# A change to a kernel

A Trainium2 kernel in Tile for eight cores. Each change is traced through the code before it is run; then its result is given, and at the end why.

## The inputs

From the reference program:

~~~python
D_MODEL = 1024
BATCH = 1
SEQ = 1024
DEPTH = 2
EPS = 1e-6
N_EVEN = (DEPTH + 1) // 2
N_ODD = DEPTH // 2
CONV_WIDTH = D_MODEL // 2
CONV_KERNEL = 31
MLSTM_HEADS = 4
MLSTM_HEAD_DIM = (D_MODEL // 2) // MLSTM_HEADS
MLSTM_WIDTH = MLSTM_HEADS * MLSTM_HEAD_DIM
MLSTM_QK_CONV = 4
MLSTM_CHUNK = 64
EVEN_IN = 2 * CONV_WIDTH + 4 * MLSTM_WIDTH + 2 * MLSTM_HEADS
GLA_HEADS = 4
GLA_KEY_DIM = (D_MODEL // 2) // GLA_HEADS
GLA_VAL_DIM = D_MODEL // GLA_HEADS
GLA_KW = GLA_HEADS * GLA_KEY_DIM
GLA_VW = GLA_HEADS * GLA_VAL_DIM
GLA_GATE_RANK = 16
GLA_TAU = 16.0
GLA_CHUNK = 64
ODD_IN = 2 * GLA_KW + 2 * GLA_VW + GLA_GATE_RANK
FFN_HIDDEN = -(-8 * D_MODEL // (3 * 256)) * 256
kernel_name = "hybrid_conv_mlstm_gla_trunk"
~~~

The reference program's inputs, by name, type and shape, before any split over the cores:

~~~text
x: bfloat16 [1, 1024, 1024]
mix_norm_g: bfloat16 [2, 1024]
ffn_norm_g: bfloat16 [2, 1024]
ffn_w1: bfloat16 [2, 1024, 2816]
ffn_w3: bfloat16 [2, 1024, 2816]
ffn_w2: bfloat16 [2, 2816, 1024]
ev_w_in: bfloat16 [1, 1024, 3080]
ev_conv_w: bfloat16 [1, 31, 512]
ev_conv_b: bfloat16 [1, 512]
ev_ln_g: bfloat16 [1, 512]
ev_ln_b: bfloat16 [1, 512]
ev_qk_conv_w: bfloat16 [1, 4, 1024]
ev_qk_conv_b: bfloat16 [1, 1024]
ev_gate_b: bfloat16 [1, 8]
ev_head_g: bfloat16 [1, 512]
ev_w_out: bfloat16 [1, 1024, 1024]
od_w_in: bfloat16 [1, 1024, 3088]
od_gate_w2: bfloat16 [1, 16, 512]
od_gate_b: bfloat16 [1, 512]
od_head_g: bfloat16 [1, 1024]
od_w_out: bfloat16 [1, 1024, 1024]
final_norm_g: bfloat16 [1024]
~~~

## The kernel

This version passes the check below. Parts that the changes do not touch are left out, as marked.

~~~python
import math
import concourse.bass as bass
from concourse import mybir
from concourse import masks
from concourse.libnrt import PhysicalAddress, logical_to_physical_core_id
from concourse.kernels.custom_comms.subchip_allgather import get_dma_mask_from_physical
F32 = mybir.dt.float32
BF = mybir.dt.bfloat16
U8 = mybir.dt.uint8
ACT = mybir.ActivationFunctionType
OP = mybir.AluOpType
AX = mybir.AxisListType
ET = mybir.EngineType
P = 128
T = 1024
D = 1024
HID = 2816
NH = HID // 128
EPS = 1e-6
GROUP = [list(range(8))]
NA = 7
NX = 4
NB = 7
NC = NH // 2
GP = [(0, 4), (4, 8), (8, NC)]
def input_shard_spec():
    eight = ("core_a", "core_b", "hbm")
    return {
        "ev_conv_w": (None, None, eight),
        "ev_conv_b": (None, eight),
    }
def kernel(tc, ins, outs):
    with tc.manual_schedule(engines={ET.SP, ET.PE, ET.Activation, ET.DVE, ET.Pool}):
        body(tc, ins, outs)
def body(tc, ins, outs):
# ... lines 36 to 47 left out
    def ps(shape, dt=F32):
        return psp.tile(shape, dt, tag="ps", name="ps")
    x = ins["x"][0]
    SYNC = mybir.DependencyInfo(mybir.DependencyClass.Sync, mybir.DependencyReason.DATA)
    def phys(arm, r):
        node = arm.node_id_4
        return logical_to_physical_core_id(arm.logical - arm.logical % 8 + r, node, trn_type="TRN2")
    class Exchanges:
        def __init__(self, outs, n=None):
            self.cm = tc.collective(replica_groups=GROUP, shared_outs=outs, sems=n or len(outs))
            self.cc = self.cm.__enter__()
            self.n = 0
        def sem(self):
            self.n += 1
            return self.cc.sems[self.n - 1]
        def send(self, out, in_, **kind):
            recv = self.sem()
            inc = self.cc.remote_dma_broadcast_einops(out, in_, remote_sem=recv, **kind)
            self.cc.wait_inc(recv, inc, acquire=[out])
            return self.cc.last_trigger
        def pair(self, out, in_):
            recv = self.sem()
            for arm in tc.SwitchCoreId([ET.Pool]):
                rank = arm.logical % 8
                count = 0
                for r in (rank ^ 1, rank):
                    pa = PhysicalAddress.from_phys(phys(arm, r), node_id=arm.node_id_4)
                    mask = get_dma_mask_from_physical(arm.pa.phys, pa.phys)
                    count += bin(mask).count("1")
                    self.cc.remote_dma(out[:, rank % 2], in_, remote_sem=recv, pid=pa.pnc, routing_id=pa.rid, dma_engine_mask=mask)
                assert count == 32
            return lambda: self.cc.wait_inc(recv, 32, acquire=[out])
        def p2p(self, sends, sources, acquire):
            recv = self.sem()
            want = set()
            for arm in tc.SwitchCoreId([ET.Pool]):
                rank = arm.logical % 8
                for r, out, in_ in sends(rank):
                    pa = PhysicalAddress.from_phys(phys(arm, r), node_id=arm.node_id_4)
                    mask = get_dma_mask_from_physical(arm.pa.phys, pa.phys)
                    self.cc.remote_dma(out, in_, remote_sem=recv, pid=pa.pnc, routing_id=pa.rid, dma_engine_mask=mask)
                want.add(sum(bin(get_dma_mask_from_physical(phys(arm, q), phys(arm, rank))).count("1") for q in sources(rank)))
            (count,) = want
            return lambda: self.cc.wait_inc(recv, count, acquire=acquire)
        def close(self):
            self.cm.__exit__(None, None, None)
    A2A = dict(rearrange="R p S c -> S p R c")
    AG = dict(repeat="R p c -> S p R c")
    gate = [None]
    def load(out, in_):
        d = nc.sync.dma_start(out=out, in_=in_)
        if gate[0] is not None:
            tc.add_manual_dep(d.ins, gate[0].ins.name, SYNC, reason="loads behind the exchange")
            gate[0] = None
        return d
    xt = act.tile([P, 8, D], BF, name="xt", tag="xt")
# ... lines 104 to 107 left out
    prA = const.tile([32, P], BF, name="prA")
# ... lines 109 to 114 left out
    w1 = act.tile([P, 8, 386], BF, name="w1")
# ... lines 116 to 122 left out
    gbr = const.tile([1, 2], BF, name="gbr")
    load(gbr[0:1, 0:1], ins["ev_gate_b"][0:1, bass.ds(hd, 1)])
    load(gbr[0:1, 1:2], ins["ev_gate_b"][0:1, bass.ds(hd + 4, 1)])
    zeros = const.tile([P, 512], BF, name="zeros")
    nc.gpsimd.memset(zeros[:], 0.0)
    ident = const.tile([P, P], BF, name="ident")
    masks.make_identity(nc, ident[:])
    prB = const.tile([64, P], BF, name="prB")
    nc.gpsimd.memset(prB[:], 0.0)
    for ph in range(2):
        nc.gpsimd.dma_start(out=prB[1 - ph : 32 - ph, 64 * ph : 64 * ph + 64], in_=ins["ev_conv_w"][0])
    for ph in range(2):
        nc.gpsimd.dma_start(out=prB[32:33, 64 * ph : 64 * ph + 64], in_=ins["ev_conv_b"][:, :])
    load(w1[:, :, 128:192], wi[:, :, bass.ds(pid * 64, 64)])
    load(w1[:, :, 192:256], wi[:, :, bass.ds(pid * 64 + 512, 64)])
# ... lines 138 to 143 left out
    xo = keep.tile([P, D], BF, name="xo")
    load(xo[:], x[bass.ds(pid * P, P), :])
    def bcast(ap1d, n, name):
        t = keep.tile([P, n], BF, name=name)
        load(t[:], ap1d.partition_broadcast(P))
        return t
    hg1 = bcast(ins["ev_head_g"][0, bass.ds(pid * 64, 64)], 64, "hg1")
    gw2 = const.tile([17, P], BF, name="gw2")
# ... lines 152 to 154 left out
    wo1 = [keep.tile([P, 4, D], BF, name="wo1%d" % i, tag=("wo", "wob")[i]) for i in range(2)]
# ... lines 156 to 158 left out
    class Pieces:
# ... lines 160 to 174 left out
        def load(self, pool, count, tag):
            for _ in range(count):
                i = len(self.tiles)
                if i >= len(self.src):
                    return
                ap, shape = self.src[i]
                t = pool.tile(shape, BF, name="w%d" % i, tag=tag)
                load(t[:], ap)
                self.tiles.append(t)
        def load_x(self, count):
            if self.t4 is None:
                self.t4 = xp.tile([P, NX, 2048], BF, name="wx", tag="xT")
            t4 = self.t4
            for j in range(self.nx, self.nx + count):
                ap, shape = self.src[len(self.tiles)]
                t = t4[:, j, 0 : shape[1] * shape[2]].rearrange("p (a b) -> p a b", b=shape[2])
                load(t, ap)
                self.tiles.append(t)
            self.nx += count
    ff0 = Pieces(0)
    ff0.load(ffw, 2, "ffw")
    mhalf = const.tile([P, 8], F32, name="mhalf")
    nc.gpsimd.memset(mhalf[:], -0.5)
    eps_t = const.tile([P, 1], F32, name="eps_t")
    nc.gpsimd.memset(eps_t[:], EPS)
    lnb = const.tile([P, 1], F32, name="lnb")
    nc.gpsimd.memset(lnb[:], -0.5 * math.log(128.0))
    ones1 = const.tile([1, P], BF, name="ones1")
    nc.gpsimd.memset(ones1[:], 1.0)
    id2 = const.tile([P, 64], BF, name="id2")
    nc.gpsimd.tensor_tensor(out=id2[:], in0=ident[:, 0:64], in1=ident[:, 64:128], op=OP.add)
    ident32 = const.tile([P, P], F32, name="ident32")
    nc.gpsimd.tensor_copy(ident32[:], ident[:])
    tri = const.tile([P, P], F32, name="tri")
    nc.gpsimd.memset(tri[:], 1.0)
    nc.gpsimd.affine_select(out=tri[:], in_=tri[:], compare_op=OP.is_ge, fill=0.0, base=0, pattern=[[1, P]], channel_multiplier=-1)
    ones = const.tile([P, P], F32, name="ones")
    nc.gpsimd.memset(ones[:], 1.0)
    big = const.tile([P, P], F32, name="big")
    nc.gpsimd.memset(big[:], 0.0)
    nc.gpsimd.affine_select(out=big[:], in_=big[:], compare_op=OP.is_ge, fill=1e30, base=0, pattern=[[1, P]], channel_multiplier=-1)
    def pow_rs(t):
        nc.gpsimd.tensor_tensor(out=t, in0=t, in1=mhalf[:, 0 : t.shape[1]], op=OP.pow)
    def split(hi, lo, src):
        nc.vector.tensor_copy(hi, src)
        nc.vector.tensor_tensor(out=lo, in0=src, in1=hi, op=OP.subtract)
    def bcast_rows(pr, hi, lo, n):
        for i in range(n):
            nc.tensor.matmul(pr[:, 128 * i : 128 * i + 128], lhsT=hi[:, i : i + 1].to_broadcast([P, P]), rhs=ident[:], start=True, stop=False)
            nc.tensor.matmul(pr[:, 128 * i : 128 * i + 128], lhsT=lo[:, i : i + 1].to_broadcast([P, P]), rhs=ident[:], start=False, stop=True)
    xT = xp.tile([P, 8, T], BF, name="xT", tag="xT")
    st8 = act.tile([P, 8], F32, name="st8")
    rs8 = act.tile([P, 8], F32, name="rs8")
    rsh = act.tile([P, 8], BF, name="rsh")
    rsl = act.tile([P, 8], BF, name="rsl")
    rsr = act.tile([P, T], F32, name="rsr", tag="rsr")
    vx = act.tile([P, 8, 130], BF, name="vx")
    nc.gpsimd.memset(vx[:, :, 64:65], 1.0)
    tog = vx[:, :, 65:129]
    gt = act.tile([P, 8, 2], F32, name="gt")
    ust = act.tile([P, 15 + 512], BF, name="ust")
    nc.gpsimd.memset(ust[:, 0:15], 0.0)
    zq = act.tile([P, T + 3], BF, name="zq")
    nc.gpsimd.memset(zq[:, 0:3], 0.0)
    qo = act.tile([P, T], BF, name="qo")
    qk = act.tile([P, 2, T], BF, name="qk")
    rcc = act.tile([P, 8, 64], BF, name="rcc")
    rch = act.tile([P, 8, 66], BF, name="rch")
    def pair_tiles(name):
        fTo = keep.tile([P, 8, 128], BF, name="fTo" + name, tag="fTo")
        XS = keep.tile([P, 2, 512], F32, name="XS" + name, tag="XS")
        RS = keep.tile([P, 3], F32, name="RS" + name, tag="RS")
        return fTo, XS, RS
    pair0 = pair_tiles("0")
    ex1 = Exchanges([qk[:], rcc[:], rch[:]] + [t[:] for t in pair0], 5)
    def front(i):
        pt = ps([P, 8, 128], BF)
        for k in range(8):
            nc.tensor.transpose(pt[:, k, :], xt[:, i, 128 * k : 128 * k + 128], ident[:])
        nc.vector.tensor_copy(xT[:, :, 128 * i : 128 * i + 128], pt[:])
        junk = work.tile([P, D], BF, name="junk", tag="junk", bufs=1)
        nc.scalar.activation(out=junk[:], in_=xt[:, i, :], func=ACT.Square, scale=float(D ** -0.5), accum_out=st8[:, i : i + 1])
    def rs_half(hf):
        s = slice(4 * hf, 4 * hf + 4)
        nc.gpsimd.tensor_scalar(out=rs8[:, s], in0=st8[:, s], scalar1=EPS, scalar2=None, op0=OP.add)
        pow_rs(rs8[:, s])
        split(rsh[:, s], rsl[:, s], rs8[:, s])
    def rsr_half(hf):
        s = slice(4 * hf, 4 * hf + 4)
        pr = ps([P, 512])
        bcast_rows(pr, rsh[:, s], rsl[:, s], 4)
        return pr
    def rsr_out(hf, pr):
        nc.vector.tensor_copy(rsr[:, 512 * hf : 512 * hf + 512], pr[:])
    def fold(eng, a, b):
        if eng is nc.vector:
            for k in range(8):
                eng.tensor_scalar(out=w1[:, k, a:b], in0=w1[:, k, a:b], scalar1=gcol[:, k : k + 1], scalar2=None, op0=OP.mult)
        else:
            eng.tensor_tensor(out=w1[:, :, a:b], in0=w1[:, :, a:b], in1=gcol[:, 0:8].unsqueeze(2).to_broadcast([P, 8, b - a]), op=OP.mult)
    def vog_mm(i2):
        pv = ps([P, 2, 256])
        for ii in range(2):
            i = 2 * i2 + ii
            for k in range(8):
                nc.tensor.matmul(pv[:, ii, 0:130], lhsT=xT[:, k, 128 * i : 128 * i + 128], rhs=w1[:, k, 256:386], start=(k == 0), stop=(k == 7))
        return pv
    def vog_out(i2, pv):
        s = slice(2 * i2, 2 * i2 + 2)
        r = rs8[:, s].unsqueeze(2)
        nc.vector.tensor_tensor(out=gt[:, s, :], in0=pv[:, :, 128:130], in1=r.to_broadcast([P, 2, 2]), op=OP.mult)
        nc.vector.tensor_tensor(
            out=vx[:, s, :].rearrange("p a (two c) -> p a two c", two=2)[:, :, :, 0:64],
            in0=pv[:, :, 0:128].rearrange("p a (two c) -> p a two c", two=2),
            in1=r.unsqueeze(3).to_broadcast([P, 2, 2, 64]),
            op=OP.mult,
        )
    def conv_mm(hf, ks=range(8), pc=None):
        pc = pc or ps([P, 512])
        for k in ks:
            nc.tensor.matmul(pc[:], lhsT=w1[:, k, 128:256], rhs=xT[:, k, 512 * hf : 512 * hf + 512], start=(k == 0), stop=(k == 7))
        return pc
    def conv_in(hf, pc):
        cz = act.tile([P, 512], F32, name="cz", tag="cz", bufs=2)
        nc.vector.tensor_tensor(out=cz[:], in0=pc[:], in1=rsr[:, 512 * hf : 512 * hf + 512], op=OP.mult)
        return cz
    def conv_th(cz):
        th = act.tile([64, 512], BF, name="th", tag="th", bufs=2)
        nc.scalar.activation(out=th[:], in_=cz[64:128, :], func=ACT.Tanh, scale=0.5)
        return cz, th
    def conv_u(hf, cz, th):
        for ph in range(2):
            nc.vector.scalar_tensor_tensor(
                out=ust[64 * ph : 64 * ph + 64, 15 + 256 * hf : 271 + 256 * hf],
                in0=th[:].rearrange("p (t two) -> p t two", two=2)[:, :, ph],
                scalar=1.0,
                in1=cz[0:64, :].rearrange("p (t two) -> p t two", two=2)[:, :, ph],
                op0=OP.add,
                op1=OP.mult,
            )
    def qk_mm(hf, ks=range(8), pq=None):
        pq = pq or ps([P, 512])
        for k in ks:
            nc.tensor.matmul(pq[:], lhsT=w1[:, k, 0:128], rhs=xT[:, k, 512 * hf : 512 * hf + 512], start=(k == 0), stop=(k == 7))
        return pq
    def qk_in(hf, pq):
        nc.vector.tensor_tensor(out=zq[:, 3 + 512 * hf : 515 + 512 * hf], in0=pq[:], in1=rsr[:, 512 * hf : 512 * hf + 512], op=OP.mult)
    def qk_conv(hf):
        pq = ps([P, 512])
        for j in range(4):
            nc.tensor.matmul(pq[:], lhsT=qd[:, j, :], rhs=zq[:, 512 * hf + j : 512 * hf + j + 512], start=(j == 0), stop=(j == 3))
        return pq
    def qk_bias(pq):
        xb_ = act.tile([P, 512], F32, name="xq", tag="cz", bufs=2)
        nc.vector.tensor_scalar(out=xb_[:], in0=pq[:], scalar1=prm[:, 41:42], scalar2=None, op0=OP.add)
        th = act.tile([P, 512], BF, name="tq", tag="tq", bufs=2)
        nc.scalar.activation(out=th[:], in_=xb_[:], func=ACT.Tanh, scale=0.5)
        return xb_, th
    def qk_silu(hf, xb_, th):
        return nc.vector.scalar_tensor_tensor(out=qo[:, 512 * hf : 512 * hf + 512], in0=th[:], scalar=1.0, in1=xb_[:], op0=OP.add, op1=OP.mult)
    def warm(n):
        pw = ps([P, 512])
        for i in range(n):
            nc.tensor.matmul(pw[:], lhsT=zeros[:, 0:128], rhs=zeros[:], start=(i == 0), stop=(i == n - 1))
# ... lines 339 to 342 left out
    gcol = const.tile([P, 32], F32, name="gcol")
# ... lines 344 to 368 left out
    pgb = ps([P, 2])
    nc.tensor.matmul(pgb[:], lhsT=ones1[:], rhs=gbr[:], start=True, stop=True)
    prm = const.tile([P, 64], F32, name="prm")
    prh = const.tile([P, 32], BF, name="prh")
    prq = const.tile([P, 4], BF, name="prq")
    wd = act.tile([P, 16, 2, 64], BF, name="wd")
    qd = act.tile([P, 4, P], BF, name="qd")
    gb = const.tile([P, 2], F32, name="gb")
    nc.vector.tensor_copy(gb[:], pgb[:])
    nc.vector.tensor_tensor(out=gt[:], in0=gt[:], in1=gb[:].unsqueeze(1).to_broadcast([P, 8, 2]), op=OP.add)
    sm = lambda name: act.tile([P, 8], F32, name=name)
    gabs, gl_, logf, incl, bcum, acol = [sm("gs%d" % n) for n in range(6)]
    ach = act.tile([P, 8], BF, name="ach")
    acl = act.tile([P, 8], BF, name="acl")
    gi = gt[:, :, 0]
    gx = gt[:, :, 1]
    nc.vector.scalar_tensor_tensor(out=gabs[:], in0=gx, scalar=-1.0, in1=gx, op0=OP.mult, op1=OP.max)
    nc.scalar.activation(out=gl_[:], in_=gabs[:], func=ACT.Exp, scale=-1.0)
    nc.scalar.activation(out=gl_[:], in_=gl_[:], func=ACT.Ln, bias=1.0)
    nc.scalar.activation(out=tog, in_=tog, func=ACT.Tanh, scale=0.5)
    nc.vector.tensor_copy(prm[:], pgB[:])
    nc.vector.tensor_scalar(out=prh[:], in0=pgB[:, 0:32], scalar1=0.5, scalar2=None, op0=OP.mult)
    nc.vector.tensor_copy(prq[:], pgB[:, 33:37])
# ... lines 392 to 395 left out
    pb = ps([P, 8])
    nc.tensor.matmul(pb[:], lhsT=tri[:], rhs=logf[:], start=True, stop=False)
    nc.tensor.matmul(pb[:], lhsT=ones[:], rhs=incl[:], start=False, stop=True)
    rsr_mm1 = rsr_half(1)
    nc.vector.tensor_copy(bcum[:], pb[:])
# ... lines 401 to 405 left out
    ph2 = prh[:].rearrange("p (m two) -> p m two", two=2)
    for ph in range(2):
        nc.gpsimd.tensor_tensor(
            out=wd[:, :, ph, :],
            in0=id2[:].unsqueeze(1).to_broadcast([P, 16, 64]),
            in1=ph2[:, :, 1 - ph : 2 - ph].to_broadcast([P, 16, 64]),
            op=OP.mult,
        )
    Mb = act.tile([P, T], F32, name="Mb")
    def max_mm(hf):
        pa = ps([P, 512])
        bcast_rows(pa, ach[:, 4 * hf : 4 * hf + 4], acl[:, 4 * hf : 4 * hf + 4], 4)
        return pa
    def max_scan(hf, pa):
        init = 0.0 if hf == 0 else Mb[:, 511:512]
        nc.vector.tensor_tensor_scan(out=Mb[:, 512 * hf : 512 * hf + 512], data0=zeros[:], data1=pa[:], initial=init, op0=OP.max, op1=OP.max)
    pz1 = qk_mm(1, range(2))
    pa0 = max_mm(0)
# ... lines 424 to 430 left out
    DW = act.tile([P, 8 * 1152], BF, name="DW")
# ... lines 432 to 436 left out
    md = [act.tile([P, 4, P], F32, name="md%d" % n, tag="md", bufs=2) for n in range(2)]
    Mbv = Mb[:].rearrange("p (j c) -> p j c", c=P)
    for hf in range(2):
        t = slice(4 * hf, 4 * hf + 4)
        nc.gpsimd.tensor_tensor(out=md[hf][:], in0=Mbv[:, t, :], in1=big[:].unsqueeze(1).to_broadcast([P, 4, P]), op=OP.add)
        nc.gpsimd.tensor_tensor(out=md[hf][:], in0=md[hf][:], in1=acol[:, t].unsqueeze(2).to_broadcast([P, 4, P]), op=OP.subtract)
    def dw_off(j, hf):
        c0, c1 = max(128 * j + 128, 512 * hf), 512 * hf + 512
        nc.scalar.activation(out=DW[:, 1024 * j + c0 : 1024 * j + c1], in_=Mb[:, c0:c1], func=ACT.Exp, scale=-1.0, bias=acol[:, j : j + 1])
    def dw_diag(hf):
        t = slice(4 * hf, 4 * hf + 4)
        nc.scalar.activation(out=DW[:].rearrange("p (j c) -> p j c", c=1152)[:, t, 0:P], in_=md[hf][:], func=ACT.Exp, scale=-1.0)
    for j in range(3):
        dw_off(j, 0)
    xq0 = qk_bias(pq0)
    xq1 = qk_bias(pq1)
# ... lines 453 to 455 left out
    pc1 = conv_mm(1)
    wait_qk = ex1.pair(qk[:], qo[:])
    gate[0] = last
    ff0.load(ffw, 5, "ffw")
    dw_diag(0)
    dw_off(0, 1)
    em = act.tile([P, 8], F32, name="em")
    def max_diag(hf):
        mj = act.tile([P, 4, P], F32, name="mj%d" % hf, tag="md", bufs=2)
        nc.gpsimd.tensor_tensor(out=mj[:], in0=Mbv[:, 4 * hf : 4 * hf + 4, :], in1=ident32[:].unsqueeze(1).to_broadcast([P, 4, P]), op=OP.mult)
        return mj
    def max_sum(hf, mj):
        w = 64
        while w > 1:
            nc.gpsimd.tensor_tensor(out=mj[:, :, 0:w], in0=mj[:, :, 0:w], in1=mj[:, :, w : 2 * w], op=OP.add)
            w //= 2
        nc.gpsimd.tensor_tensor(out=em[:, 4 * hf : 4 * hf + 4].unsqueeze(2), in0=mj[:, :, 0:1], in1=mj[:, :, 1:2], op=OP.add)
# ... lines 473 to 476 left out
    cth0 = conv_th(cz0)
    dw_diag(1)
    max_sum(1, max_diag(1))
    nc.gpsimd.tensor_tensor(out=em[:], in0=bcum[:], in1=em[:], op=OP.add)
    dw_off(1, 1)
    dw_off(2, 1)
    conv_u(0, *cth0)
    cz1 = conv_in(1, pc1)
    cth1 = conv_th(cz1)
    dw_off(3, 1)
    dw_off(4, 1)
    dw_off(5, 1)
    cc = act.tile([64, T], BF, name="cc")
    cc2 = cc[:].rearrange("p (t two) -> p t two", two=2)
    def conv_dw(hf, ms=range(16), pcv=None):
        pcv = pcv or ps([P, 256])
        for m in ms:
            nc.tensor.matmul(pcv[:], lhsT=wd[:, m, :, :].rearrange("p a b -> p (a b)"), rhs=ust[:, 256 * hf + m : 256 * hf + m + 256], start=(m == 0), stop=(m == 15))
        return pcv
    def conv_bias(hf, pcv):
        o = slice(256 * hf, 256 * hf + 256)
        nc.vector.tensor_scalar(out=cc2[:, o, 0], in0=pcv[0:64, :], scalar1=prm[0:64, 32:33], scalar2=None, op0=OP.add)
        nc.vector.tensor_scalar(out=cc2[:, o, 1], in0=pcv[64:128, :], scalar1=prm[64:128, 32:33], scalar2=None, op0=OP.add)
    payc = act.tile([P, 8, 64], BF, name="payc")
    def conv_send():
        pct = ps([P, 8, 64], BF)
        for i in range(8):
            nc.tensor.transpose(pct[:, i, :], cc[:, 128 * i : 128 * i + 128], ident[0:64, 0:64])
        gate[0] = nc.vector.tensor_copy(payc[:], pct[:])
        ex1.send(rcc[:], payc[:], **A2A)
    PTS = act.tile([P, 8192], BF, name="PTS", tag="xt")
    PT = PTS[:, 0:4608]
    nscr = [0]
    SC = 0.25 * float(128 ** -0.5)
    def score(j, c0, c1, on_act):
        w = c1 - c0
        pS = ps([P, 512])
        nc.tensor.matmul(pS[:, 0:w], lhsT=qk[:, 1, 128 * j : 128 * j + 128], rhs=qk[:, 0, c0:c1], start=True, stop=True)
        o = slice(poff[j] + c0 - 128 * j, poff[j] + c1 - 128 * j)
        d = slice(1024 * j + c0, 1024 * j + c1)
        if on_act:
            a = 4608 + 512 * (nscr[0] % 6)
            nscr[0] += 1
            nc.scalar.activation(out=PTS[:, a : a + w], in_=pS[:, 0:w], func=ACT.Copy, scale=SC)
            nc.vector.tensor_tensor(out=PT[:, o], in0=PTS[:, a : a + w], in1=DW[:, d], op=OP.mult)
        else:
            nc.vector.scalar_tensor_tensor(out=PT[:, o], in0=pS[:, 0:w], scalar=SC, in1=DW[:, d], op0=OP.mult, op1=OP.mult)
    payh = act.tile([P, 8, 66], BF, name="payh")
    hn = act.tile([P, 8, 64], BF, name="hn")
    sqh = work.tile([P, 8, 64], BF, name="sqh", tag="junk", bufs=1)
    den = sm("den")
    ss1 = sm("ss1")
    po = {}
    def av(hf):
        po[hf] = ps([P, 4, 65])
        for ii in range(4):
            i = 4 * hf + ii
            for j in range(i + 1):
                o = poff[j] + 128 * (i - j)
                nc.tensor.matmul(po[hf][:, ii, :], lhsT=PT[:, o : o + 128], rhs=vx[:, j, 0:65], start=(j == 0), stop=(j == i))
    def av_out(hf):
        p = po[hf]
        s = slice(4 * hf, 4 * hf + 4)
        nc.vector.scalar_tensor_tensor(out=den[:, s], in0=p[:, :, 64], scalar=-1.0, in1=em[:, s], op0=OP.mult, op1=OP.max)
        nc.vector.tensor_tensor(out=den[:, s], in0=p[:, :, 64], in1=den[:, s], op=OP.max)
        yield
        nc.vector.reciprocal(out=den[:, s], in_=den[:, s])
        yield
        hm = act.tile([P, 4, 64], BF, name="hm", tag="hm", bufs=2)
        nc.vector.scalar_tensor_tensor(out=hm[:], in0=p[:, :, 0:64], scalar=0.5, in1=den[:, s].unsqueeze(2).to_broadcast([P, 4, 64]), op0=OP.mult, op1=OP.mult)
        yield
        nc.vector.scalar_tensor_tensor(out=hn[:, s, :], in0=tog[:, s, :], scalar=1.0, in1=hm[:], op0=OP.add, op1=OP.mult)
        na = 4 if hf == 0 else 2
        for ii in range(na):
            i = 4 * hf + ii
            nc.scalar.activation(out=sqh[:, i, :], in_=hn[:, i, :], func=ACT.Square, accum_out=ss1[:, i : i + 1])
        yield
        eng = nc.gpsimd if hf == 0 else nc.vector
        eng.tensor_tensor(out=payh[:, s, 0:64], in0=hn[:, s, :], in1=hg1[:].unsqueeze(1).to_broadcast([P, 4, 64]), op=OP.mult)
        for ii in range(na, 4):
            i = 4 * hf + ii
            nc.vector.scalar_tensor_tensor(out=sqh[:, i, :], in0=hn[:, i, :], scalar=1.0, in1=hn[:, i, :], op0=OP.mult, op1=OP.mult, accum_out=ss1[:, i : i + 1])
        yield
        split(payh[:, s, 64], payh[:, s, 65], ss1[:, s])
        yield
    catT = keep.tile([P, 8, 128], BF, name="catT1", tag="catT")
    rccf = rcc[:].rearrange("p a b -> p (a b)")
    cst = act.tile([P, 4], F32, name="cst")
    score(0, 0, 512, False)
    score(1, 128, 512, False)
    pv0 = conv_dw(0)
    conv_u(1, *cth1)
    score(2, 256, 512, False)
    score(3, 384, 512, False)
    score(0, 512, 1024, True)
    score(1, 512, 1024, True)
    score(2, 512, 1024, True)
    score(3, 512, 1024, True)
    pv1 = conv_dw(1)
    conv_bias(0, pv0)
    dw_off(6, 1)
    conv_bias(1, pv1)
    av(0)
    nc.scalar.activation(out=em[:], in_=em[:], func=ACT.Exp, scale=-1.0)
    score(4, 512, 1024, True)
    conv_send()
    ff0.load_x(2)
    steps = av_out(0)
    next(steps)
    next(steps)
    score(5, 640, 1024, True)
    next(steps)
    nc.scalar.activation(out=PTS[:, 7680:8192], in_=rccf, func=ACT.Identity, scale=1.0 / 512, accum_out=cst[:, 0:1])
    nc.gpsimd.tensor_scalar(out=cst[:, 1:2], in0=cst[:, 0:1], scalar1=-float(512 ** -0.5), scalar2=None, op0=OP.mult)
    for j in range(6, 8):
        score(j, 128 * j, 1024, False)
        next(steps)
    av(1)
    warm(6)
    nc.scalar.activation(out=PTS[:, 7680:8192], in_=rccf, func=ACT.Square, scale=float(512 ** -0.5), bias=cst[:, 1:2], accum_out=cst[:, 2:3])
    nc.gpsimd.tensor_scalar(out=cst[:, 3:4], in0=cst[:, 2:3], scalar1=EPS, scalar2=None, op0=OP.add)
    pow_rs(cst[:, 3:4])
    late = av_out(1)
    for _ in range(3):
        next(late)
    next(steps)
    for _ in late:
        pass
    nc.scalar.preload_act_table_set("silu_and_others")
    gate[0] = ex1.send(rch[:], payh[:], **A2A)
    un = act.tile([P, 512], BF, name="un")
    nc.vector.tensor_scalar(out=un[:], in0=rccf, scalar1=cst[:, 0:1], scalar2=cst[:, 3:4], op0=OP.subtract, op1=OP.mult)
    pun = ps([P, 4, 128], BF)
    for r in range(4):
        nc.tensor.transpose(pun[:, r, :], un[:, 128 * r : 128 * r + 128], ident[:])
    for r in range(4):
        nc.scalar.activation(out=catT[:, r, :], in_=pun[:, r, :], func=ACT.Silu, scale=prm[:, 43 + r : 44 + r], bias=prm[:, 47 + r : 48 + r])
    OPC = [(0, 512), (512, 768), (768, 1024)]
    def op_mm(py, catT, wo, rs, pieces=range(3)):
        for j in pieces:
            a, b = OPC[j]
            for r in rs:
                nc.tensor.matmul(py[j][:], lhsT=catT[:, r, :], rhs=wo[r // 4][:, r % 4, a:b], start=(r == 0), stop=(r == 7))
    def resid(py, res, rs, n, xn, xb, st2):
        c = slice(512 * n, 512 * n + 512)
        for o in (xb, xn):
            if o is None:
                continue
            if rs is None:
                nc.vector.tensor_tensor(out=o[:, c], in0=py[:], in1=res[:, c], op=OP.add)
            else:
                nc.vector.scalar_tensor_tensor(out=o[:, c], in0=py[:], scalar=rs, in1=res[:, c], op0=OP.mult, op1=OP.add)
        junk = work.tile([P, D], BF, name="junk", tag="junk", bufs=1)
        nc.scalar.activation(out=junk[:, 0:512], in_=xn[:, c], func=ACT.Square, scale=float(D ** -0.5), accum_out=st2[:, n : n + 1])
    def rs_of(sa, sb):
        rs = keep.tile([P, 1], F32, name="rs1", tag="rs1", bufs=2)
        nc.vector.tensor_scalar(out=rs[:], in0=sa, scalar1=sb, scalar2=EPS, op0=OP.add, op1=OP.add)
        pow_rs(rs[:])
        return rs
    def outproj(py, mm, res, l, name):
        xn = keep.tile([P, D], F32, name="xr" + name, tag="xa")
        xb = work.tile([P, D], BF, name="xb", tag="xb")
        st2 = work.tile([P, 2], F32, name="st2", tag="st2")
        fT = keep.tile([P, 8, 128], BF, name="fT" + name, tag="fT")
        def add(j):
            a, b = OPC[j]
            nc.vector.tensor_tensor(out=xb[:, a:b], in0=py[j][:], in1=res[:, a:b], op=OP.add)
        def trans(j):
            a, b = OPC[j]
            pt = ps([P, (b - a) // 128, 128], BF)
            for k in range(a // 128, b // 128):
                nc.tensor.transpose(pt[:, k - a // 128, :], xb[:, 128 * k : 128 * k + 128], ident[:])
            return pt
        def evac(j, pt, k):
            o = pt[:, k - OPC[j][0] // 128, :]
            g = gcol[:, 16 + 8 * l + k : 17 + 8 * l + k]
            if k in (4, 5, 7):
                nc.vector.tensor_scalar(out=fT[:, k, :], in0=o, scalar1=g, scalar2=None, op0=OP.mult)
            else:
                nc.scalar.activation(out=fT[:, k, :], in_=o, func=ACT.Copy, scale=g)
        mm(0)
# ... lines 658 to 674 left out
        for (a, b), p in zip(OPC, py):
            nc.vector.tensor_tensor(out=xn[:, a:b], in0=p[:], in1=res[:, a:b], op=OP.add)
            if a == 512:
                continue
            a = 512 if a else 0
            junk = work.tile([P, D], BF, name="junk", tag="junk", bufs=1)
            nc.scalar.activation(out=junk[:, 0:512], in_=xn[:, a : a + 512], func=ACT.Square, scale=float(D ** -0.5), accum_out=st2[:, a // 512 : a // 512 + 1])
# ... lines 682 to 684 left out
    s4 = act.tile([P, 4], F32, name="s4")
# ... lines 686 to 689 left out
    hmn = act.tile([P, 4, 2, 64], BF, name="hmn")
# ... lines 691 to 700 left out
    def ffn(pcs, fT, st_in, xin, pair, open_group, after, cuts, name, hook):
        exA, fTo, XS, RS = pair
        gT = keep.tile([P, 2, NC, 128], BF, name="gT" + name, tag="gT")
        wait_f = exA.p2p(lambda rank: [(rank ^ 1, fTo[:], fT[:])], lambda rank: [rank ^ 1], [fTo[:]])
        pabs = {}
        def mm(j, own):
            if own:
                pabs[j] = ps([P, 2, 2, 128])
            for wi_ in range(2):
                w = pcs.tiles[2 * (j // 2) + wi_]
                c = slice(128 * (j % 2), 128 * (j % 2) + 128)
                for k in range(8):
                    nc.tensor.matmul(pabs[j][:, wi_, 1 - own, :], lhsT=w[:, k, c], rhs=(fT if own else fTo)[:, k, :], start=(k == 0), stop=(k == 7))
        for j in range(4):
            mm(j, 1)
        wait_f()
        rs = rs_of(st_in[:, 0:1], st_in[:, 1:2])
        def sends(rank):
            l = []
            for r in (rank ^ 1, rank):
                l.append((r, XS[:, rank % 2, :], xin[:, 512 * (r % 2) : 512 * (r % 2) + 512]))
                l.append((r, RS[:, rank % 2 : rank % 2 + 1], rs[:]))
            l.append((rank ^ 1, RS[:, 2:3], rs[:]))
            return l
        wait_x = exA.p2p(sends, lambda rank: [rank, rank, rank ^ 1, rank ^ 1, rank ^ 1], [XS[:], RS[:]])
        hl = work.tile([P, 2, 2], BF, name="hl", tag="hl")
# ... lines 727 to 732 left out
        rr = keep.tile([P, 2, 128], F32, name="rr", tag="rr")
        def glu(j):
            pab = pabs.pop(j)
            ta = work.tile([P, 2, 128], F32, name="ta", tag="ta")
            nc.vector.tensor_tensor(out=ta[:], in0=pab[:, 0, :, :], in1=rr[:], op=OP.mult)
            sl = work.tile([P, 2, 128], F32, name="sl", tag="sl")
            nc.scalar.activation(out=sl[:], in_=ta[:], func=ACT.Silu)
            return sl, pab, j
        def gmul(sl, pab, j):
            return nc.vector.tensor_tensor(out=gT[:, :, j, :], in0=sl[:], in1=pab[:, 1, :, :], op=OP.mult)
        ex, GT = open_group()
        hook(0)
        def post(i):
            j0, j1 = GP[i]
            acq = [GT[t][:, NC * h + j0 : NC * h + j1, :] for t in range(2) for h in range(2)]
            def sends(rank):
                m = rank % 2
                o = slice(NC * m + j0, NC * m + j1)
                return [(r, GT[t][:, o, :], gT[:, t ^ m, j0:j1, :]) for r in (rank ^ 1, rank) for t in range(2)]
            return ex.p2p(sends, lambda rank: [rank, rank, rank ^ 1, rank ^ 1], acq)
# ... lines 753 to 760 left out
        for j in range(NC + 1):
            if 4 <= j < NC:
                mm(j, 1)
                mm(j, 0)
            nxt = glu(j) if j < NC else None
            if pend:
                last = gmul(*pend)
# ... lines 768 to 784 left out
        xn = keep.tile([P, 2, 512], F32, name="xf" + name, tag="xb")
# ... lines 786 to 802 left out
        for t in range(2):
            mine = [c for c in cuts if c[0] == t]
            for phase in ([(0, 1), (2,)] if t == 0 else [(0, 1, 2)]):
                for c in mine:
                    run(*c, phase)
        after(*pend.pop())
        return xn
    Wk = const.tile([P, 4, 128], BF, name="Wk")
    Wb = const.tile([P, 128], BF, name="Wb")
    bm = const.tile([P, P], U8, name="bm")
    bd = const.tile([P, P], F32, name="bd")
    tb = const.tile([P, P], F32, name="tb")
    lb = const.tile([P, P], F32, name="lb")
    gp = nc.gpsimd
    def blockdiag(B):
        gp.memset(bd[:], 1.0)
        v = bd[:].rearrange("p (b c) -> p b c", c=B)
        gp.affine_select(out=v, in_=v, compare_op=OP.is_ge, fill=0.0, base=0, pattern=[[-B, P // B], [0, B]], channel_multiplier=1)
        gp.affine_select(out=v, in_=v, compare_op=OP.is_ge, fill=0.0, base=B - 1, pattern=[[B, P // B], [0, B]], channel_multiplier=-1)
        gp.tensor_tensor(out=tb[:], in0=tri[:], in1=bd[:], op=OP.mult)
        gp.tensor_tensor(out=lb[:], in0=bd[:], in1=tb[:], op=OP.subtract)
    def halves(t, B):
        return t.rearrange("p (b two c) -> p b two c", two=2, c=B)
    def consts2():
        gp.tensor_copy(Wk[:, 0, :], tri[:])
        gp.tensor_tensor(out=Wk[:, 1, :], in0=ones[:], in1=tri[:], op=OP.subtract)
        for n_, B in ((2, 64), (3, 32)):
            blockdiag(B)
            gp.tensor_copy(halves(Wk[:, n_, :], B)[:, :, 0, :], halves(lb[:], B)[:, :, 0, :])
            gp.tensor_copy(halves(Wk[:, n_, :], B)[:, :, 1, :], halves(tb[:], B)[:, :, 1, :])
        gp.tensor_copy(bm[:], tb[:])
        blockdiag(16)
        gp.tensor_scalar(out=halves(Wb[:], 16)[:, :, 0, :], in0=halves(lb[:], 16)[:, :, 0, :], scalar1=-1.0, scalar2=None, op0=OP.mult)
        gp.tensor_copy(halves(Wb[:], 16)[:, :, 1, :], halves(tb[:], 16)[:, :, 1, :])
# ... lines 837 to 839 left out
    h2 = [hp.tile([P, 8, 512], BF, name="h2%d" % n) for n in range(2)]
    fb = tc.sbuf_pool(name="ffb", bufs=1, reuse_waits="tile")
    ffb = fb.__enter__()
    def load_b(pcs, n):
        while len(pcs.tiles) < len(pcs.src) and n:
            pcs.load(ffb, 1, "b%d" % len(pcs.tiles))
            n -= 1
    def tiles_GT(name):
        return [ffb.tile([P, NH, 128], BF, name="GT%s%d" % (name, t)) for t in range(2)]
    w2v_ = ins["od_w_in"][0].rearrange("(k p) n -> p k n", p=P)
    w2 = keep.tile([P, 8, 384], BF, name="w2")
    wgl = keep.tile([P, 4, 16], BF, name="wgl")
# ... lines 852 to 856 left out
    def fold_w2():
        for a, b, o in parts:
            for k in range(8):
                nc.vector.tensor_scalar(out=w2[:, k, a:b], in0=w2[:, k, a:b], scalar1=gcol[:, 8 + k : 9 + k], scalar2=None, op0=OP.mult)
        nc.vector.tensor_tensor(out=wgl[:], in0=wgl[:], in1=prm[:, 52:56].unsqueeze(2).to_broadcast([P, 4, 16]), op=OP.mult)
    def load_w2(sel):
        for a, b, o in sel:
            load(w2[:, :, a:b], w2v_[:, :, bass.ds(o, b - a)])
    def hook0(i):
        if i == 0:
            consts2()
        if i == 1:
            load_w2(parts[:2])
            load(wgl[:], w2v_[:, bass.ds(half * 4, 4), 3072:3088])
        if i == 2:
            load_w2(parts[2:])
            ff1.load(ffw, 1, "ffw")
        if i == 3:
            ff1.load(ffw, 2, "ffw")
            fold_w2()
    wo2 = [keep.tile([P, 4, D], BF, name="wo2%d" % i, tag=("wo", "wob")[i]) for i in range(2)]
    wov = ins["od_w_out"][0].rearrange("(r p) n -> p r n", p=P)
    nT = [keep.tile([P, 512], BF, name="nT%d" % n) for n in range(2)]
    nR = keep.tile([P, 2, 18], BF, name="nR")
    hR = hp.tile([P, 8, 2, 18], BF, name="hR")
    xres = keep.tile([P, 2, 512], F32, name="xres")
    def h2k(k, r):
        return h2[r % 2][:, r - r % 2 + k // 4, 128 * (k % 4) : 128 * (k % 4) + 128]
    def q_mm(pq, t):
        for k in range(8):
            rhs = h2[t][:].rearrange("p (q m) c -> p m q c", m=2)[:, k // 4, :, 128 * (k % 4) : 128 * (k % 4) + 128]
            nc.tensor.matmul(pq[:], lhsT=w2[:, k, 0:128], rhs=rhs, start=(k == 0), stop=(k == 7))
    st2f = keep.tile([P, 3], F32, name="st2f")
# ... lines 890 to 893 left out
    def gather(t, a, b, py, xin, rs, xn, ex):
        if a == 0:
            xbs.append(work.tile([P, 512], BF, name="xb", tag="xb"))
# ... lines 897 to 906 left out
        junk = work.tile([P, D], BF, name="junk", tag="junk", bufs=1)
# ... lines 908 to 924 left out
    def open0():
        GT = tiles_GT("0")
        return Exchanges([GT[0][:], GT[1][:], h2[0][:], h2[1][:, :, 0:256], h2[1][:, :, 256:512], hR[:], xres[:]], 8), GT
# ... lines 928 to 933 left out
    pay2 = act.tile([P, 8, 130], BF, name="pay2")
    rc2 = act.tile([P, 8, 130], BF, name="rc2")
    q2 = act.tile([P, 2, T], BF, name="q2")
    qo2 = act.tile([P, T], BF, name="qo2")
    pair1 = pair_tiles("1")
    ex3 = Exchanges([q2[:], rc2[:]] + [t[:] for t in pair1], 4)
    zt = act.tile([P, 8, 256], BF, name="zt")
    sr = act.tile([P, 8, 128], BF, name="sr")
    rsg = act.tile([P, 8], F32, name="rsg")
    ssg = act.tile([P, 8], F32, name="ssg")
    rsh2 = act.tile([P, 8], BF, name="rsh2")
    rsl2 = act.tile([P, 8], BF, name="rsl2")
    glr = act.tile([P, 8, 16], F32, name="glr")
    glb = act.tile([P, 8, 16], BF, name="glb")
    glT = act.tile([17, T], BF, name="glT")
    c64q = act.tile([P, 8, 64], BF, name="c64q")
    c64k = act.tile([P, 8, 128], BF, name="c64k")
    c32q = act.tile([P, 8, 2, 32], BF, name="c32q")
    c32k = [act.tile([P, 8, 128], BF, name="c32k%d" % a) for a in range(2)]
    AT = act.tile([P, 8, 128], BF, name="AT")
# ... lines 954 to 957 left out
    def rsr2_out(t):
        pr = ps([P, 512])
        bcast_rows(pr, rsh2[:, t::2], rsl2[:, t::2], 4)
        rsr2 = act.tile([P, 512], F32, name="rsr2", tag="f32", bufs=3)
        nc.vector.tensor_copy(rsr2[:], pr[:])
        return rsr2
    def q_out(t, pq, rsr2):
        o = qo2[:].rearrange("p (q t c) -> p q t c", t=2, c=128)[:, :, t, :]
        return nc.vector.tensor_tensor(out=o, in0=pq[:], in1=rsr2[:].rearrange("p (q c) -> p q c", c=128), op=OP.mult)
    def z_mm(r, pv=None, tiles=(0, 1)):
        pv = pv or ps([P, 2, 256])
        for a in tiles:
            for k in range(8):
                nc.tensor.matmul(pv[:, a, :], lhsT=h2k(k, r + 2 * a), rhs=w2[:, k, 128:384], start=(k == 0), stop=(k == 7))
        return pv
    def z_out(pv, r):
        t = slice(r, r + 3, 2)
        nc.vector.tensor_tensor(out=zt[:, t, :], in0=pv[:], in1=rsg[:, t].unsqueeze(2).to_broadcast([P, 2, 256]), op=OP.mult)
    la = act.tile([P, 8, 128], BF, name="la", tag="la")
    def gl_t(hf):
        pgl = ps([16, 512], BF)
        for ii in range(4):
            nc.tensor.transpose(pgl[:, 128 * ii : 128 * ii + 128], glb[:, 4 * hf + ii, :], ident[:])
        nc.vector.tensor_copy(glT[0:16, 512 * hf : 512 * hf + 512], pgl[:])
    def logits(hf):
        pg = ps([P, 4, 128])
        for ii in range(4):
            i = 4 * hf + ii
            nc.tensor.matmul(pg[:, ii, :], lhsT=glT[:, 128 * i : 128 * i + 128], rhs=gw2[:], start=True, stop=True)
        ab = act.tile([P, 4, 128], F32, name="ab", tag="f32", bufs=3)
        nc.scalar.activation(out=ab[:], in_=pg[:], func=ACT.Abs)
        nc.scalar.activation(out=ab[:], in_=ab[:], func=ACT.Exp, scale=-1.0)
        nc.scalar.activation(out=ab[:], in_=ab[:], func=ACT.Ln, bias=1.0)
        return pg, ab
    def la_out(hf, pg, ab):
        nc.vector.scalar_tensor_tensor(out=la[:, 4 * hf : 4 * hf + 4, :], in0=pg[:], scalar=0.0, in1=ab[:], op0=OP.min, op1=OP.subtract)
    ers = {}
    def gate_exp(hf):
        t = slice(4 * hf, 4 * hf + 4)
        ers[hf] = act.tile([P, 4, 128], F32, name="er", tag="f32", bufs=3)
        nc.scalar.activation(out=ers[hf][:], in_=zt[:, t, 128:256], func=ACT.Exp, scale=-1.0)
    def gate_sig(hf):
        er = ers[hf]
        nc.scalar.activation(out=er[:], in_=er[:], func=ACT.Ln, bias=1.0)
        nc.scalar.activation(out=er[:], in_=er[:], func=ACT.Exp, scale=-1.0)
    def gate_mul(hf):
        t = slice(4 * hf, 4 * hf + 4)
        nc.gpsimd.tensor_tensor(out=sr[:, t, :], in0=zt[:, t, 128:256], in1=ers[hf][:], op=OP.mult)
    q3 = q2[:, 0, :].rearrange("p (a b) -> p a b", b=128)
    k3 = q2[:, 1, :].rearrange("p (a b) -> p a b", b=128)
    IT = 1.0 / 16.0
    EX = act.tile([P, 8, 4, 128], BF, name="EX")
    eb = [act.tile([P, 8, 128], BF, name="eb%d" % s) for s in range(2)]
    kb = act.tile([P, 8, 128], BF, name="kb")
    qb = act.tile([P, 8, 128], BF, name="qb")
    bq = act.tile([P, 8, 128], BF, name="bq")
    bk = act.tile([P, 8, 128], BF, name="bk")
    kbt = act.tile([P, 8, 128], BF, name="kbt")
    dec = act.tile([P, 8], F32, name="dec")
    Sb = [act.tile([P, 128], BF, name="Sb%d" % i) for i in range(7)]
    ss2 = act.tile([P, 8], F32, name="ss2")
    Sf = [None]
    def kinds(hf):
        for i in range(4 * hf, 4 * hf + 4):
            pe = ps([P, 4, 128])
            nc.tensor.matmul(pe[:], lhsT=la[:, i, :], rhs=Wk[:], start=True, stop=True)
            nc.scalar.activation(out=EX[:, i, :, :], in_=pe[:], func=ACT.Exp, scale=IT)
        pe = ps([P, 4, 128])
        for ii in range(4):
            nc.tensor.matmul(pe[:, ii, :], lhsT=la[:, 4 * hf + ii, :], rhs=Wb[:], start=True, stop=True)
        return pe
    def base_clip(pe):
        clb = act.tile([P, 4, 128], F32, name="clb", tag="clb", bufs=2)
        nc.vector.tensor_scalar(out=clb[:], in0=pe[:], scalar1=80.0 * 16, scalar2=-80.0 * 16, op0=OP.min, op1=OP.max)
        return clb
    def base(hf, clb):
        s = slice(4 * hf, 4 * hf + 4)
        for e, sc in ((eb[1], -IT), (eb[0], IT)):
            nc.scalar.activation(out=e[:, s, :], in_=clb[:], func=ACT.Exp, scale=sc)
    def mul(out, a, b, eng=nc.vector):
        eng.tensor_tensor(out=out, in0=a, in1=b, op=OP.mult)
    def mul_kb(hf):
        t = slice(4 * hf, 4 * hf + 4)
        mul(kb[:, t, :], k3[:, t, :], EX[:, t, 1, :])
    def mul_qb(hf):
        t = slice(4 * hf, 4 * hf + 4)
        mul(qb[:, t, :], q3[:, t, :], EX[:, t, 0, :], nc.gpsimd)
    def mul_k(hf):
        t = slice(4 * hf, 4 * hf + 4)
        mul(c64k[:, t, 0:64], k3[:, t, 0:64], EX[:, t, 2, 0:64])
        for a in (1, 0):
            b0 = 64 * a
            mul(c32k[a][:, t, b0 : b0 + 32], k3[:, t, b0 : b0 + 32], EX[:, t, 3, b0 : b0 + 32])
    def mul_q(hf, eng):
        t = slice(4 * hf, 4 * hf + 4)
        mul(c64q[:, t, :], q3[:, t, 64:128], EX[:, t, 2, 64:128], eng)
        for a in (1, 0):
            b0 = 64 * a
            mul(c32q[:, t, a, :], q3[:, t, b0 + 32 : b0 + 64], EX[:, t, 3, b0 + 32 : b0 + 64], eng)
    def dec_out(hf):
        t = slice(4 * hf, 4 * hf + 4)
        nc.vector.tensor_copy(dec[:, t].unsqueeze(2), EX[:, t, 0, 127:128])
    def mul_bk(hf):
        t = slice(4 * hf, 4 * hf + 4)
        mul(bk[:, t, :], k3[:, t, :], eb[1][:, t, :])
    def mul_bq(hf, eng):
        t = slice(4 * hf, 4 * hf + 4)
        mul(bq[:, t, :], q3[:, t, :], eb[0][:, t, :], eng)
    def ktrans(hf):
        n = 4 if hf == 0 else 3
        pkt = ps([P, 4, 128], BF)
        for ii in range(n):
            nc.tensor.transpose(pkt[:, ii, :], kb[:, 4 * hf + ii, :], ident[:])
        nc.scalar.copy(out=kbt[:, 4 * hf : 4 * hf + n, :], in_=pkt[:, 0:n, :])
    def far_mm(hf):
        pA = ps([P, 4, 128])
        for ii in range(4):
            i = 4 * hf + ii
            nc.tensor.matmul(pA[:, ii, 64:128], lhsT=c64k[:, i, :], rhs=c64q[:, i, :], start=True, stop=False)
            nc.tensor.matmul(pA[:, ii, 96:128], lhsT=c32k[1][:, i, :], rhs=c32q[:, i, 1, :], start=False, stop=True)
            nc.tensor.matmul(pA[:, ii, 32:64], lhsT=c32k[0][:, i, :], rhs=c32q[:, i, 0, :], start=True, stop=True)
        return pA
    def far_out(hf, pA):
        nc.scalar.copy(out=AT[:, 4 * hf : 4 * hf + 4, 32:128], in_=pA[:, :, 32:128])
    def near_mm(hf):
        pB = ps([P, 4, 128])
        for ii in range(4):
            i = 4 * hf + ii
            nc.tensor.matmul(pB[:, ii, :], lhsT=bk[:, i, :], rhs=bq[:, i, :], start=True, stop=True)
        return pB
    def near_out(hf, pB):
        s = slice(4 * hf, 4 * hf + 4)
        nc.vector.copy_predicated(out=AT[:, s, :], mask=bm[:].unsqueeze(1).to_broadcast([P, 4, 128]), data=pB[:])
    def kv_mm(hf):
        pkv = ps([P, 4, 128])
        for ii in range(4 if hf == 0 else 3):
            i = 4 * hf + ii
            nc.tensor.matmul(pkv[:, ii, :], lhsT=kbt[:, i, :], rhs=zt[:, i, 0:128], start=True, stop=True)
        return pkv
    def states(hf, pkv):
        for ii in range(4 if hf == 0 else 3):
            i = 4 * hf + ii
            Sn = act.tile([P, 128], F32, name="S", tag="S", bufs=3)
            if Sf[0] is None:
                nc.vector.tensor_copy(Sn[:], pkv[:, ii, :])
            else:
                nc.vector.scalar_tensor_tensor(out=Sn[:], in0=Sf[0][:], scalar=dec[:, i : i + 1], in1=pkv[:, ii, :], op0=OP.mult, op1=OP.add)
            Sf[0] = Sn
            nc.gpsimd.tensor_copy(out=Sb[i][:], in_=Sn[:])
            yield
        yield
    def o_mm(hf):
        pos = [ps([P, 2, 128]) for _ in range(2)]
        for ii in range(4):
            i = 4 * hf + ii
            po = pos[ii // 2]
            nc.tensor.matmul(po[:, ii % 2, :], lhsT=AT[:, i, :], rhs=zt[:, i, 0:128], start=True, stop=(i == 0))
            if i > 0:
                nc.tensor.matmul(po[:, ii % 2, :], lhsT=qb[:, i, :], rhs=Sb[i - 1][:], start=False, stop=True)
        return pos
    def o_out(hf, pos):
        t = slice(4 * hf, 4 * hf + 4)
        sq2 = act.tile([P, 4, 128], BF, name="sq2", tag="sq2")
        def square(ii):
            i = 4 * hf + ii
            nc.scalar.activation(out=sq2[:, ii, :], in_=pos[ii // 2][:, ii % 2, :], func=ACT.Square, accum_out=ss2[:, i : i + 1])
        def pay(b):
            i = 4 * hf + 2 * b
            nc.vector.tensor_tensor(out=pay2[:, i : i + 2, 0:128], in0=pos[b][:], in1=sr[:, i : i + 2, :], op=OP.mult)
# ... lines 1127 to 1133 left out
    A, B = range(4), range(4, 8)
# ... lines 1135 to 1223 left out
    r4 = act.tile([P, 4], F32, name="r4")
# ... lines 1225 to 1228 left out
    cat2 = act.tile([P, 8, 128], BF, name="cat2", tag="la")
    for h in range(4):
        nc.vector.tensor_scalar(out=cat2[:, 2 * h : 2 * h + 2, :], in0=rc2[:, 2 * h : 2 * h + 2, 0:128], scalar1=r4[:, h : h + 1], scalar2=None, op0=OP.mult)
    catT2 = keep.tile([P, 8, 128], BF, name="catT2", tag="catT")
# ... lines 1233 to 1247 left out
    fall2 = [ffb.tile([P, 4, 2, 514], BF, name="fall%d" % t) for t in range(2)]
    fo = [f[:, 0, 0, :] for f in fall2]
    fscaled = [ffb.tile([P, 4, D], BF, name="fs%d" % t) for t in range(2)]
    st3 = keep.tile([P, 2, 3], F32, name="st3")
    rf = keep.tile([P, 2, 4], F32, name="rf")
    ov = outs[0][0].rearrange("(q t p) c -> p q t c", p=P, t=2)
    def tail(t, ex, a, b, waits):
        f = fall2[t]
        recv = ex.cc.sems[3 + t]
        for arm in tc.SwitchCoreId([ET.Pool]):
            rank = arm.logical % 8
            pa = PhysicalAddress.from_phys(phys(arm, 0), node_id=arm.node_id_4)
            mask = get_dma_mask_from_physical(arm.pa.phys, pa.phys)
            if rank:
                ex.cc.remote_dma(f[:, rank // 2, rank % 2, a:b], fo[t][:, a:b], remote_sem=recv, pid=pa.pnc, routing_id=pa.rid, dma_engine_mask=mask)
            if rank == 0 and waits:
                count = sum(bin(get_dma_mask_from_physical(phys(arm, r_), phys(arm, 0))).count("1") for r_ in range(1, 8))
                ex.cc.wait_inc(recv, waits * count, acquire=[f[:]])
    CUT1 = [(0, 0, 256), (0, 256, 512), (1, 0, 192), (1, 192, 384), (1, 384, 512)]
    def final(t, a, b, py, xin, rs, xn, ex):
        nc.vector.scalar_tensor_tensor(out=xn, in0=py[:], scalar=rs, in1=xin, op0=OP.mult, op1=OP.add)
        nc.vector.tensor_tensor(out=fo[t][:, a:b], in0=xn, in1=gfin[:, a:b], op=OP.mult)
        junk = work.tile([P, D], BF, name="junk", tag="junk", bufs=1)
# ... lines 1271 to 1291 left out
    def factors(t):
        nc.vector.tensor_reduce(out=rf[:, t, :], in_=fall2[t][:, :, :, 512:514], axis=AX.XY, op=OP.add)
        nc.scalar.activation(out=rf[:, t, :], in_=rf[:, t, :], func=ACT.Ln, bias=eps_t[:])
        nc.scalar.activation(out=rf[:, t, :], in_=rf[:, t, :], func=ACT.Exp, scale=-0.5)
    def scale(t, qs, on_act):
        for q in qs:
            i = fall2[t][:, q, :, 0:512]
            o = fscaled[t][:, q, :].rearrange("p (m c) -> p m c", m=2)
            if q < on_act:
                nc.vector.tensor_scalar(out=o, in0=i, scalar1=rf[:, t, q : q + 1], scalar2=None, op0=OP.mult)
            else:
                nc.scalar.activation(out=o, in_=i, func=ACT.Copy, scale=rf[:, t, q : q + 1])
        nc.sync.dma_start(out=ov[:, qs[0] : qs[-1] + 1, t, :], in_=fscaled[t][:, qs[0] : qs[-1] + 1, :])
    def hook1(i):
        if i == 3:
            nc.scalar.preload_act_table_set("natural_log_exp_and_others")
    def open1():
        GT = tiles_GT("1")
        for f in fall2:
            nc.gpsimd.memset(f[:], 0.0)
        return Exchanges([GT[0][:], GT[1][:], fall2[0][:], fall2[1][:]], 5), GT
# ... lines 1313 to 1317 left out
~~~

## The check

Each version is built for the chip and then run in the instruction-level simulator with its race detector on. The run must end, and the outputs must be finite and agree with the reference within bounds. A version can fail by a data race, a semaphore race, a deadlock, NaN or inf, wrong values, a read of memory that it has not written, or a refusal by the build. The simulator fills memory that was never written with NaN and refuses most reads of bytes that still belong to an earlier tile. Tile gives a tile its slot at its first write; tiles of one tag take their slots in the order in which the code first writes them, while other ready work may be reordered; a deadlock over slots is found when the kernel is built.

## Change 1, to the kernel above

~~~diff
--- before.py
+++ after.py
@@ -495,13 +495,19 @@
         return pcv
     def conv_bias(hf, pcv):
         o = slice(256 * hf, 256 * hf + 256)
-        nc.vector.tensor_scalar(out=cc2[:, o, 0], in0=pcv[0:64, :], scalar1=prm[0:64, 32:33], scalar2=None, op0=OP.add)
-        nc.vector.tensor_scalar(out=cc2[:, o, 1], in0=pcv[64:128, :], scalar1=prm[64:128, 32:33], scalar2=None, op0=OP.add)
+        for ph in range(2):
+            c = slice(64 * ph, 64 * ph + 64)
+            if hf == 0:
+                nc.scalar.activation(out=cc2[:, o, ph], in_=pcv[c, :], func=ACT.Identity, bias=prm[c, 32:33])
+            else:
+                nc.vector.tensor_scalar(out=cc2[:, o, ph], in0=pcv[c, :], scalar1=prm[c, 32:33], scalar2=None, op0=OP.add)
     payc = act.tile([P, 8, 64], BF, name="payc")
-    def conv_send():
+    def conv_trans():
         pct = ps([P, 8, 64], BF)
         for i in range(8):
             nc.tensor.transpose(pct[:, i, :], cc[:, 128 * i : 128 * i + 128], ident[0:64, 0:64])
+        return pct
+    def conv_send(pct):
         gate[0] = nc.vector.tensor_copy(payc[:], pct[:])
         ex1.send(rcc[:], payc[:], **A2A)
     PTS = act.tile([P, 8192], BF, name="PTS", tag="xt")
@@ -509,9 +515,14 @@
     nscr = [0]
     SC = 0.25 * float(128 ** -0.5)
     def score(j, c0, c1, on_act):
+        score_out(score_mm(j, c0, c1), on_act)
+    def score_mm(j, c0, c1):
+        pS = ps([P, 512])
+        nc.tensor.matmul(pS[:, 0 : c1 - c0], lhsT=qk[:, 1, 128 * j : 128 * j + 128], rhs=qk[:, 0, c0:c1], start=True, stop=True)
+        return pS, j, c0, c1
+    def score_out(sc, on_act):
+        pS, j, c0, c1 = sc
         w = c1 - c0
-        pS = ps([P, 512])
-        nc.tensor.matmul(pS[:, 0:w], lhsT=qk[:, 1, 128 * j : 128 * j + 128], rhs=qk[:, 0, c0:c1], start=True, stop=True)
         o = slice(poff[j] + c0 - 128 * j, poff[j] + c1 - 128 * j)
         d = slice(1024 * j + c0, 1024 * j + c1)
         if on_act:
@@ -573,24 +584,24 @@
     score(2, 512, 1024, True)
     score(3, 512, 1024, True)
     pv1 = conv_dw(1)
+    dw_off(6, 1)
     conv_bias(0, pv0)
-    dw_off(6, 1)
     conv_bias(1, pv1)
     av(0)
     nc.scalar.activation(out=em[:], in_=em[:], func=ACT.Exp, scale=-1.0)
-    score(4, 512, 1024, True)
-    conv_send()
+    sc = [score_mm(j, max(512, 128 * j), 1024) for j in range(4, 8)]
+    pct = conv_trans()
+    score_out(sc[2], False)
+    conv_send(pct)
     ff0.load_x(2)
+    score_out(sc[3], False)
+    score_out(sc[0], True)
+    score_out(sc[1], True)
     steps = av_out(0)
-    next(steps)
-    next(steps)
-    score(5, 640, 1024, True)
-    next(steps)
+    for _ in range(5):
+        next(steps)
     nc.scalar.activation(out=PTS[:, 7680:8192], in_=rccf, func=ACT.Identity, scale=1.0 / 512, accum_out=cst[:, 0:1])
     nc.gpsimd.tensor_scalar(out=cst[:, 1:2], in0=cst[:, 0:1], scalar1=-float(512 ** -0.5), scalar2=None, op0=OP.mult)
-    for j in range(6, 8):
-        score(j, 128 * j, 1024, False)
-        next(steps)
     av(1)
     warm(6)
     nc.scalar.activation(out=PTS[:, 7680:8192], in_=rccf, func=ACT.Square, scale=float(512 ** -0.5), bias=cst[:, 1:2], accum_out=cst[:, 2:3])
~~~

### Trace

1. Hunks in order.
 - `conv_bias`: half 0 moves to `nc.scalar.activation(... ACT.Identity, bias=prm[c, 32:33])`; half 1 stays on VectorE. Touches `pcv` (PSUM), `prm`, `cc`.
 - `conv_send` splits into `conv_trans` (tile `pct`, tag "ps") and `conv_send(pct)`.
 - `score` splits into `score_mm` (tile `pS`, tag "ps") and `score_out` (`PTS`, `PT`, `DW`, `nscr`).
 - Call site: `dw_off(6, 1)` goes before `conv_bias(0, pv0)`; four `score_mm` run ahead; `conv_trans` comes before any of their `score_out`; the evacuation order is 6, 7, 4, 5; five `next(steps)` run together; the loop over 6 and 7 goes.

2. Operands of the ScalarE bias. For `ph = 1`, `c = slice(64, 128)`: input `pcv[64:128, :]` is [64, 256] in PSUM, bias `prm[64:128, 32:33]` is [64, 1] fp32, output `cc2[:, 0:256, 1]` is [64, 256] bf16 in SBUF at partition 0. Can ScalarE read at partition 64 and write at 0? `conv_th` does so with `in_=cz[64:128, :]` into a [64, 512] tile. The bias starts where the input starts. The Trainium skill's ScalarE page lists scale and bias as immediates or per-partition pointer operands and computes func(scale*in+bias), so Identity gives in + prm, the sum VectorE made. ScalarE reads PSUM. `prm` is written by `nc.vector.tensor_copy(prm[:], pgB[:])` long before. Legal, and the same value.

3. Coverage of `cc`. Half 0 has `o = 0:256`, and with `(t two)` it fills columns 0 to 511, both parities on ScalarE; half 1 fills 512 to 1023 on VectorE. No two engines share a column range. `conv_trans` reads columns 128*i to 128*i+127: i = 0 reads 0–127 (ScalarE), i = 3 reads 384–511 (ScalarE), i = 7 reads 896–1023 (VectorE). The reads therefore have two producers, both traced accesses of tile `cc` ahead of the transposes, so Tile orders PE behind both. All bytes are written.

4. Score indices. `max(512, 128 * j)` gives 512, 640, 768, 896 for j = 4..7. The old calls used 512, 640, and `128 * j` = 768, 896. Widths are 512, 384, 256, 128. `sc[2]` is j = 6 and `sc[3]` is j = 7, both with `False` as before; `sc[0]`, `sc[1]` are j = 4, 5 with `True`. Offsets use the j, c0, c1 carried in the tuple, so evacuation order does not alter where `PT` is written. The name `sc` inside `score_out` is its parameter and does not disturb the outer list.

5. Are the `DW` operands ready? For j = 6 the read is 6144+768 to 6144+1023. The diagonal 6912–7039 comes from `dw_diag(1)` (1152*6 = 6912), and 7040–7167 from `dw_off(6, 1)` with c0 = 896, now issued earlier. For j = 7 the read is 8064–8191, all diagonal. For j = 4 and 5, `dw_off(4, 1)` and `dw_off(5, 1)` precede. Nothing is read before its writer.

6. Scratch in `PTS`. On-ACT calls were scores 0–3 (nscr 0..3), then 4, 5 (nscr 4, 5). Now `sc[0]` takes nscr 4, a = 6656, and `sc[1]` takes 5, a = 7168, ending at 7552 of 7680. The statistic's junk at 7680–8191 stays apart. No slot is reused.

7. PSUM slots. Is there a cycle because four `pS` and `pct` are held at once? Tiles by first write: pv0, scores 2, 3, 0, 1, 2, 3, pv1, po[0], sc 4, 5, 6, 7, pct, po[1], pw. The pool's `bufs` is in left-out lines; PSUM has eight banks, and each tile fits one bank ([P, 512] fp32 is 2 KiB). Slots come free as earlier tiles are evacuated: the scores by VectorE or ScalarE, pv0 by `conv_bias(0, pv0)`, now on ScalarE, and pv1 by `conv_bias(1)`. Each release is earlier in its own engine's order than anything that waits on the new tile. Peak live is po[0], four sc and pct, six. At eight there is room; with six slots it would also fit.

8. Engine orders, looking for a cross wait. ScalarE: copies for scores 0–3, `dw_off(6)`, two bias activations, em Exp, copies for 4 and 5, four Squares, Identity over `rccf`. The bias waits on `conv_dw(0)`, which PE issued before scores 3 and 0–3. PE: `conv_dw(1)`, `av(0)`, four scores, eight transposes, `av(1)`. `av(0)` waits on `PT` for j below 4, written by VectorE before `conv_bias(1)`. VectorE: `conv_bias(1)`, score 6, payc copy, 7, 4, 5, `den`. Score 6 waits on a PE matmul preceding the transposes; the payc copy waits on the transposes, which wait on neither 6 nor 7. No loop closes.

9. Across cores: `ex1.send(rcc[:], payc[:], **A2A)` is fed by the payc copy. ScalarE's Identity on `rccf` waits for all peers; nothing feeding payc lies after that Identity on any engine. Scores 4 and 5 on ScalarE precede it, and `av(1)` follows. On Pool the send and its `wait_inc` precede step five's `payh` multiply, as do `cst` operations after; none of them feeds a peer's rcc payload. Semaphore numbering still runs pair, rcc, rch, then the ffn's, so counts hold.

10. Generator count. Before: two, one, two in the loop, one late, six in total. After: five and then the late `next(steps)`, six. The sixth yields after `split(payh[:, s, 64], ...)`, so it does not raise StopIteration. In step five `na` is 4, so the VectorE square loop is empty for half 0, and the four Squares on ScalarE precede `split`. `em` is exponentiated before `den` reads it.

11. `gate[0]` is set by `conv_send(pct)` and consumed by the first load in `load_x(2)`; the copy precedes it with no dependence on SP. The xT slot's readers are older projections, not the moved code.

12. Weighing. No fault follows. The riskiest access is PE's transposes of `cc` from two producers while six PSUM tiles live; `sc[2]`'s evacuation and the payc copy drain it in an order PE does not contradict. The remaining doubt is the unseen slot count. Forecast: the version passes.

Verdict before the run: it passes the check (chance of passing: 90 in 100).

### Result

The version passed the check.

## Why change 1 passed

A near version read memory that it had not written, or went out of bounds:

~~~text
concourse.bass_interp.WorkerFailure: Worker process crashed during simulation: 3 (exit code 1), 4 (exit code 1), 7 (exit code 1), 8 (exit code 1)
Worker 3 raised RuntimeError: Attempt to read data for sbuf tensor payh_1648 (id: 93) accessed memory that's partially uninitialized
(The other workers' errors are in this exception's `raised`, and on stderr.)
~~~

From that version to this one:

~~~diff
--- before.py
+++ after.py
@@ -599,5 +599,5 @@
     score_out(sc[1], True)
     steps = av_out(0)
-    for _ in range(4):
+    for _ in range(5):
         next(steps)
     nc.scalar.activation(out=PTS[:, 7680:8192], in_=rccf, func=ACT.Identity, scale=1.0 / 512, accum_out=cst[:, 0:1])
~~~

The easiest break is in call counting. `av_out(0)` is a generator with six `yield`s. Its last piece, `split(payh[:, s, 64], payh[:, s, 65], ss1[:, s])`, runs only on the sixth `next(steps)`. The kernel before the change made two, one and two calls (the last two in the loop over scores 6 and 7), then one more after three `next(late)`. The change removes that loop and its two calls, and `for _ in range(5): next(steps)` restores five. The late `next(steps)` is the sixth, ahead of `ex1.send(rch[:], payh[:], **A2A)`.

The near version had `range(4)`. Five calls stop after the `payh[:, s, 0:64]` multiply, so columns 64 and 65 of `payh` tiles 0 to 3 are never written. `late` fills only tiles 4 to 7. The message names `payh` as "partially uninitialized"; the likely reader is that send. The deciding rule is in the code: a generator's body advances only as often as it is called. The check supplies the refusal of unwritten reads.

The moved scores hold because `score_out` carries its own `j, c0, c1`, and their `DW` operands are issued earlier. Both halves of `cc` are filled before the transposes that read them.

On a chip. No chip run of this version is shown, and a pass in the simulator leaves that open.

The trace in hindsight. The forecast was right. Step 10 decided it: five calls plus the late one make six, and the sixth runs `split`, exactly what the near version lacked.

Step 7 is false at "Peak live is po[0], four sc and pct, six". Transposes 0 to 3 read only `cc` columns 0 to 511, so `pct` can be written while `pv1` still awaits `conv_bias(1, pv1)`: seven can be live. Step 12 repeats the six.

Step 9 is false where it puts `wait_inc` in Pool's order: the call only declares that the semaphore will gain a count and holds no engine. The Identity waits because it reads `rcc`, which the send names in `acquire=`. The `cst` operations also come after step five's `payh` multiply on Pool, not before it. Neither slip changes the forecast.

Step 7's slot counts rested on the unprinted `bufs`; its six-slot remark was not run. The pass settles that the build accepts the held PSUM tiles and that this simulator accepts the ScalarE bias on partitions 64 to 127.

To carry over. When a change merges or removes calls that advance a generator of instructions, count its `yield`s against every remaining `next`, and check that the last piece runs before the first read of what it writes.
